# A change to a kernel

A Trainium2 kernel in raw Bass. Each change is traced through the code before it is run; then its result is given, and at the end why.

## The inputs

From the reference program:

~~~python
D_MODEL = 1024
BATCH = 1
SEQ = 512
DEPTH = 2
GRID_W = 64
CTX_LEN = 256
N_EVEN = (DEPTH + 1) // 2
N_ODD = DEPTH // 2
EPS = 1e-6
NA_HEADS = 8
NA_HEAD_DIM = 64
D_A = NA_HEADS * NA_HEAD_DIM
NA_WIN_H_MAX = 8
NA_WIN_W = 16
D_B = 512
CONV_WIDTH = 31
D_IN_AB = 3 * D_A + 2 * D_B
ML_HEADS = 8
ML_QK_DIM = 64
ML_V_DIM = 128
D_CQK = ML_HEADS * ML_QK_DIM
D_CV = ML_HEADS * ML_V_DIM
ML_SHORT_CONV = 5
ML_CHUNK = 128
D_IN_C = 2 * D_CQK + 2 * D_CV + 4 * ML_HEADS
ROPE_BASE = 10000.0
D_FF = ((math.ceil(8 * D_MODEL / 3) + 255) // 256) * 256
kernel_name = 'hybrid_na_conformer_mlstm_dit_block'
_drawn_inputs = setup_inputs
def setup_inputs(seed: int = 0) -> dict:
    key = jax.random.key(seed)
    ks = iter(jax.random.split(key, 40))
    nrm = lambda shape, s: jax.random.normal(next(ks), shape, jnp.float32) * s
    D = D_MODEL
    inp = {}
    inp['x'] = nrm((BATCH, SEQ, D), 1.0)
    inp['c'] = nrm((BATCH, D), 1.0)
    inp['ctx'] = nrm((BATCH, CTX_LEN, D), 1.0)
    inp['c_ctx'] = nrm((D,), 1.0)
    inp['ada_w'] = nrm((DEPTH, D, 6 * D), 0.5 * D ** -0.5)
    inp['ada_b'] = nrm((DEPTH, 6 * D), 0.02)
    inp['norm_mix_g'] = 1.0 + nrm((DEPTH, D), 0.02)
    inp['norm_ffn_g'] = 1.0 + nrm((DEPTH, D), 0.02)
    inp['ffn_w_gate'] = nrm((DEPTH, D, D_FF), D ** -0.5)
    inp['ffn_w_up'] = nrm((DEPTH, D, D_FF), D ** -0.5)
    inp['ffn_w_down'] = nrm((DEPTH, D_FF, D), D_FF ** -0.5)
    inp['ab_w_in'] = nrm((N_EVEN, D, D_IN_AB), D ** -0.5)
    inp['na_q_norm_g'] = 1.0 + nrm((N_EVEN, NA_HEAD_DIM), 0.02)
    inp['na_k_norm_g'] = 1.0 + nrm((N_EVEN, NA_HEAD_DIM), 0.02)
    inp['na_rpb'] = nrm((N_EVEN, NA_HEADS, 2 * NA_WIN_H_MAX - 1, 2 * NA_WIN_W - 1), 0.1)
    inp['conv_w'] = nrm((N_EVEN, CONV_WIDTH, D_B), CONV_WIDTH ** -0.5)
    inp['conv_b'] = nrm((N_EVEN, D_B), 0.02)
    inp['conv_ln_g'] = 1.0 + nrm((N_EVEN, D_B), 0.02)
    inp['conv_ln_b'] = nrm((N_EVEN, D_B), 0.02)
    inp['ab_w_out'] = nrm((N_EVEN, D_A + D_B, D), (D_A + D_B) ** -0.5)
    inp['ml_w_in'] = nrm((N_ODD, D, D_IN_C), D ** -0.5)
    inp['ml_conv_w'] = nrm((N_ODD, ML_SHORT_CONV, 2 * D_CQK), ML_SHORT_CONV ** -0.5)
    inp['ml_conv_b'] = nrm((N_ODD, 2 * D_CQK), 0.02)
    inp['ml_gate_b'] = jnp.concatenate([nrm((N_ODD, 2 * ML_HEADS), 0.1),
                                        3.0 + nrm((N_ODD, 2 * ML_HEADS), 0.5)], axis=-1)
    inp['ml_norm_g'] = 1.0 + nrm((N_ODD, D_CV), 0.02)
    inp['ml_w_out'] = nrm((N_ODD, D_CV, D), D_CV ** -0.5)
    return inp
def setup_inputs(seed=0):
    import zlib
    import numpy as np
    out = dict(_drawn_inputs(seed))
    spreads = {}
    factors = {'norm_mix_g': 8.0,
     'norm_ffn_g': 6.523,
     'na_q_norm_g': 8.0,
     'na_k_norm_g': 8.0,
     'na_rpb': 8.0,
     'conv_b': 8.0,
     'conv_ln_g': 24.254,
     'conv_ln_b': 25.829,
     'ml_conv_b': 64.0,
     'ml_norm_g': 64.0}
    for name, (base, spread) in spreads.items():
        noise = np.random.default_rng([zlib.crc32(name.encode()), seed]).standard_normal(out[name].shape)
        drawn = base * np.exp(spread * noise) if base else spread * noise
        out[name] = __import__('jax').numpy.asarray(drawn.astype(out[name].dtype))
    for name, factor in factors.items():
        out[name] = (out[name] * factor).astype(out[name].dtype)
    return out
~~~

## The kernel

This version passes the check below. Parts that the changes do not touch are left out, as marked.

~~~python
import concourse.bass as bass
from concourse import mybir
from contextlib import ExitStack
import numpy as np
D = 1024
KT = D // 128
LAT, CTX = 512, 256
T = LAT + CTX
F = 2816
FT = F // 128
GD_END = 20
GROUPS = ((0, 6), (6, 6), (12, 6), (18, 4))
# ... lines 13 to 51 left out
VSLOT = {1: 0, 2: 1, 3: 2, 5: 3, 6: 4, 0: 5, 4: 6}
VPIECES = ((1, 64, 128), (2, 192, 128), (3, 320, 128), (5, 512, 128), (6, 640, 128), (0, 0, 64), (4, 448, 64))
def key_blocks(t):
    out = [(5, 0, 128), (6, 128, 128)]
    if t < 4:
        n0 = 64 if t == 0 else 128
        n1 = 64 if t == 3 else 128
        out += sorted([(t, 256, n0), (t + 1, 256 + n0, n1)], key=lambda b: -b[2])
    return out
AB = tuple((x[0], int(x[1])) for x in "g0 u0 g1 u1 V0 q0 k0 g2 u2 V1 q1 k1 g3 u3 q2 k2 V2 q3 k3 V3".split())
AB_P = {x: p for p, x in enumerate(AB)}
AB_ROWS = tuple(R_V + hp if kind == "V" else R_AB + 4 * hp + "qkug".index(kind) for kind, hp in AB)
PRE = 10
NU = 24
SLOT_K = ((0, 3), (3, 6), (6, 8))
ADA_R = 16
TAIL = 17
# ... lines 69 to 92 left out
def program(nc, A, out):
# ... lines 94 to 96 left out
    with ctx:
        def sb(name, shape, dt=f32):
            return ctx.enter_context(nc.sbuf_tensor(name, shape, dt))
        def sem(name):
            return ctx.enter_context(nc.semaphore(name))
        X = sb("X", [128, KT, T])
        with nc.sbuf_tensor("h_early", [128, 2, KT * T], f32) as h_early:
# ... lines 104 to 121 left out
        with nc.sbuf_tensor("scr", [128, NSCR], f32) as scr:
# ... lines 123 to 128 left out
        PS = ctx.enter_context(nc.psum_tensor("PS", [128, 8, 512], f32))
# ... lines 130 to 150 left out
        ring, at = carve(scr, 0, 2, T)
        ring0 = adaw[:, :, :].rearrange("p a n -> p (a n)")[:, 0:2 * T].rearrange("p (a n) -> p a n", a=2)
        nacc, at = carve(scr, 9216, T)
        nrs, at = carve(scr, at, T)
        assert at <= NSCR
        sg, at = carve(scr, 0, T)
        ftmp, at = carve(scr, at, T)
        p1s, at = carve(scr, at, HALF)
        u2s, at = carve(scr, at, HALF)
        u3s, at = carve(scr, at, HALF)
        u4s, at = carve(scr, at, HALF)
        slot4_raw, at = carve(scr, at, 1024)
        adr_f, at = carve(scr, at, 384)
        assert at == SUM_AT
        tw_raw, at = carve(scr, at, 2, 2, 4 * HALF)
# ... lines 166 to 192 left out
        SPAN = LAT + CTX + 30
        glu0, at = carve(Xf, 0, SPAN + 30)
        glu1, at = carve(Xf, at, SPAN + 30)
        braw, at = carve(Xf, at, ROWS, 8, 32)
        vT, at = carve(Xf, at, T)
        adr_m, at = carve(Xf, at, 256)
        sq, at = carve(Xf, at, T)
# ... lines 200 to 202 left out
        convy012, at = carve(c_dn, 0, 3, SPAN)
        dg, at = carve(c_dn, at, 2, 2, 128)
        assert at <= 4 * T
        bx1, at = carve(c_up, 0, 448 + 512 + 448)
        sgm, at = carve(c_up, at, T)
        convy3, _ = carve(c_up, 4 * T - SPAN, SPAN)
        assert at <= 4 * T - SPAN
        convy = [convy012[:, 0], convy012[:, 1], convy012[:, 2], convy3]
        Vt, at = carve(scr, 0, 7, 512)
        bx0, at = carve(scr, at, 448 + 512 + 448)
        bx = (bx0, bx1)
        qBs, at = carve(scr, at, 2, T)
        kBs, at = carve(scr, at, 2, T)
        Pb, at = carve(scr, at, 2, 2, 512)
        PTs, at = carve(scr, at, 2, 512)
        atmp, at = carve(scr, at, 16)
        assert at <= NSCR, at
        BX = (0, 448, 960)
        lnt, at = carve(h_early[:, 0], 0, 4, T)
        lnm, at = carve(h_early[:, 0], at, T)
        lno, _ = carve(h_early[:, 1], 0, 2, T)
        hsum, at = carve(Xf, 0, CH, 8, 128)
        qkr, at = carve(Xf, at, 2, 2, LAT)
        assert at <= KT * T
        m_up, m_dn = c_early[:, 0], c_early[:, 1]
        vaug_0, at = carve(m_up, 0, 2, NC, 129)
        Sst_0, at = carve(m_up, at, 2, 6, 129)
        kw, at = carve(m_up, at, 2, NC, 128)
        vt_0, at = carve(m_up, at, T)
        qs, at = carve(m_up, at, LAT)
        assert at <= KT * T
        qpad, at = carve(m_dn, 0, LAT + 4)
        kpad, at = carve(m_dn, at, LAT + CTX + 8)
        ks, at = carve(m_dn, at, LAT + 4 + CTX)
        vt_1, at = carve(m_dn, at, T)
        assert at <= KT * T
        og = m_dn.rearrange("p (k t) -> p k t", k=KT)[:, :, 0:LAT]
        vaug_1, at = carve(scr, 0, 2, NC, 129)
        Sst_1, at = carve(scr, at, 2, 6, 129)
        Eb, at = carve(scr, at, LAT)
        Pm, at = carve(scr, at, 2, LAT)
        qi, at = carve(scr, at, 2, LAT)
        kqm, at = carve(scr, at, LAT)
        ib, at = carve(scr, at, LAT)
        rsel, at = carve(scr, at, LAT)
        mt, at = carve(scr, at, LAT)
        otmp, at = carve(scr, at, 2, LAT)
        sqd = [m_dn[:, 768 * (4 + c // 2) + 512 + 128 * (c % 2):768 * (4 + c // 2) + 640 + 128 * (c % 2)] for c in range(CH)]
        nga, at = carve(scr, at, 96)
        assert at <= 9216, at
        vaug, Sst, vt = (vaug_0, vaug_1), (Sst_0, Sst_1), (vt_0, vt_1)
        adf = adaw[:, :, :].rearrange("p a n -> p (a n)")
        gT, at = carve(adf, 0, T)
        ab0, at = carve(adf, at, 2 * NC, 8)
        lf, at = carve(adf, at, 2 * NC, 8)
        bb, at = carve(adf, at, 2, 96)
        ga, at = carve(adf, at, 96)
        gm8, at = carve(adf, at, 130)
        be8, at = carve(adf, at, 130)
        m8, at = carve(adf, at, 132)
        mB, at = carve(adf, at, 96)
        rcol, at = carve(adf, at, 96)
        ge, _ = carve(scr, 10752, 3, 96)
        gx, _ = carve(scr, 11040, 96)
        dcomb, at = carve(adf, at, 2, 6)
        den, at = carve(adf, at, 2, CH)
        ssq, at = carve(adf, at, 2, CH)
        gb = scr[:, 6912:6913]
        assert at <= 2048, at
        grows = scr[:, 9216:9824]
        cmrow, dM, nrow = grows[0:48, 0:256], grows[0:48, 256:352], grows[0:48, 352:608].rearrange("p (d n) -> p d n", d=2)
        eps, qg8 = sb("eps", [128, 1]), sb("qg8", [128, 1])
        wg_raw = scr[:, 6656:6912]
        wg_hi, wg_lo = (v[:, 6, 0:256].rearrange("p (k n) -> p k n", k=KT) for v in (c_hi, c_lo))
        s_raw = [sem("raw0_loaded"), sem("raw1_loaded")]
        s_hi, s_lo, s_gemm = sem("w_hi_ready"), sem("w_lo_ready"), sem("product_done")
        s_gf = [sem("psum0_free"), sem("psum1_free")]
        s_small, s_x, s_const = sem("small_loaded"), sem("x_loaded"), sem("const_loaded")
        s_trig = sem("trig_loaded")
        s_xp = [sem(f"x_part{i}_loaded") for i in range(4)]
        s_ada0 = [sem(f"ada_first{i}_loaded") for i in range(4)]
        s_adl = [sem("ada0_loaded"), sem("ada1_loaded")]
        s_adf = [sem(f"ada_ffn{i}_loaded") for i in range(3)]
        s_pw = [[sem(f"pair{e}_{c}_loaded") for c in "gu"] for e in range(2)]
        s_bh, s_bl, s_bp, s_sb = sem("block_hi_ready"), sem("block_lo_ready"), sem("block_done"), sem("weight_sum_ready")
        s_sn, s_g0, s_u0, s_u1 = sem("partial_copied"), sem("gate0_summed"), sem("up0_summed"), sem("up1_summed")
        s_u2, s_u3, s_u4, s_g1s = sem("sum2_ready"), sem("sum3_ready"), sem("sum4_ready"), sem("gate1_summed")
        s_s0, s_s1, s_f = sem("gate0_silu"), sem("gate1_silu"), sem("half_gated")
        s_tz, s_ty, s_ts = sem("h_whole_pool"), sem("h_whole"), sem("h_sum_ready")
        s_th, s_tl = [sem(f"h_sum{i}_hi") for i in range(4)], [sem(f"h_sum{i}_lo") for i in range(4)]
        s_b12 = sem("b12_read")
        s_sT, s_adm, s_mod, s_amod = sem("cond_ready"), sem("ada_product_done"), sem("mod_ready"), sem("amod_ready")
        s_sz, s_adr, s_ads = sem("cond_zeroed"), sem("ada_rows_copied"), sem("ada_sums_done")
        s_nsq, s_nss, s_nrs = sem("norm_square_ready"), sem("norm_sum_done"), sem("norm_rstd_ready")
        s_nln, s_nu, s_nacc = sem("norm_log_ready"), sem("norm_scaled_ready"), sem("norm_squares_added")
# ... lines 298 to 303 stand in the diff
        s_mx = sem("max_ready")
        s_Tr, s_PT, s_O, s_ahi, s_alo = (sem("probs_transposed"), sem("probsT_ready"), sem("attn_done"),
                                         sem("attn_hi_ready"), sem("attn_lo_ready"))
        s_conv = sem("conv_step")
        s_sc, s_sg = sem("qk_scaled"), sem("gate_sigmoid")
        s_lns, s_lnp, s_lna, s_lnd, s_cat = sem("ln_stat_done"), sem("ln_act"), sem("ln_rstd"), sem("ln_step"), sem("cat_ready")
        s_q8, s_eps, s_xpart = sem("gain_scaled"), sem("eps_set"), sem("x_latent_updated")
        s_rel = sem('relu_done')
        s_PTa, s_rr = sem("probsT_full_ready"), sem("rsum_inverse")
        s_spill, s_back = sem("x_spilled"), sem("x_back")
        s_gw, s_wgh, s_wgl, s_g1, s_g2 = sem("gatew_loaded"), sem("gatew_hi"), sem("gatew_lo"), sem("gate_pe"), sem("gate_dve")
        s_g3, s_fn = sem("gate_act"), sem("forget_negated")
        s_pad, s_mcv, s_sil, s_rot, s_rope = sem("padded"), sem("mconv_step"), sem("silu_ready"), sem("rot_done"), sem("rope_step")
        s_kT, s_kw, s_vt1, s_vtp, s_va = sem("k_transposed"), sem("kw_ready"), sem("vt_ready"), sem("vt_transposed"), sem("vaug_ready")
        s_su, s_st = sem("update_done"), sem("state_step")
        s_kq, s_rs2, s_R, s_E2, s_ib, s_qi = (sem("kq_done"), sem("rsel_ready"), sem("R_done"), sem("E_ready"),
                                              sem("inter_ready"), sem("qi_ready"))
        s_km, s_Pm, s_num, s_den, s_hs, s_ha = (sem("kqm_ready"), sem("pm_ready"), sem("num_done"), sem("den_step"),
                                                sem("head_out"), sem("head_sum"))
        s_rn, s_rna, s_hn = sem("rms_act"), sem("rms_dve"), sem("head_normed")
        s_hT, s_og, s_otmp, s_ohi, s_ocat = (sem("headT_done"), sem("o_sigmoid"), sem("o_tmp"), sem("o_hi"), sem("ocat_ready"))
        s_out = sem("out_stored")
        block = ctx.enter_context(nc.Block())
        NORM_T = (T, T, T, LAT)
        def norm_cols(w):
            return ((0, 0, LAT), (1, LAT, T)) if NORM_T[w] == T else ((0, 0, LAT),)
        def slot_free(engine, q, b):
            g = FIRST.index(q) if q in FIRST else None
            if b >= 5:
                engine.wait_ge(s_bp, 7 * q + b - 2)
            elif g is None:
                engine.wait_ge(s_bp, 7 * (q - 1) + (1, 2, 6, 7, 5)[b])
            elif b < 4:
                engine.wait_ge(s_gemm, R_F0 + 2 * PLAIN + 8 * g - (b < 2))
            else:
                engine.wait_ge(s_adm, 48 + 12 * g)
        @block.sync
        def _(sp):
            trig = CN["cos"][0]
            sp.dma_start(small[:], A["small"]).then_inc(s_small, 16)
            for i in range(4):
                sp.dma_start(X[:, 2 * i:2 * i + 2], A["xT"][:, 2 * i:2 * i + 2]).then_inc(s_xp[i], 16)
            sp.dma_start(const[:, 0:trig], A["const"][:, 0:trig]).then_inc(s_const, 16)
            for i in range(4):
                for c in range(2):
                    src = A["ada"][8 * c + 2 * i:8 * c + 2 * i + 2].rearrange("a p n -> p a n")
                    sp.dma_start(ada_w0[i][:, 2 * c:2 * c + 2], src).then_inc(s_ada0[i], 16)
                if i == 0:
                    for r in range(2):
                        sp.dma_start(raw[:, r], A["w"][AB_ROWS[r]]).then_inc(s_raw[r], 16)
            sp.dma_start(const[:, trig:NCN], A["const"][:, trig:NCN]).then_inc(s_trig, 16)
            for p in range(2, 20):
                sp.wait_ge(s_lo, p - 1)
                sp.dma_start(raw[:, p % 2], A["w"][AB_ROWS[p]]).then_inc(s_raw[p % 2], 16)
            with sp.Fori(10, R_F0 // 2 + PLAIN) as i:
                r = sp.snap(2 * i)
                for j in range(2):
                    src = A["w"][bass.ds(sp.snap(r + j), 1)].rearrange("a p n -> p (a n)")
                    sp.wait_ge(s_lo, r + (j - 1))
                    sp.dma_start(raw[:, j], src).then_inc(s_raw[j], 16)
            R = R_F0 + 2 * PLAIN
            for g in range(len(GROUPS)):
                for q in range(FIRST[g], PAIRS[g]):
                    for c in range(2):
                        if q == FIRST[g]:
                            sp.wait_ge(s_lo, R - 1 + c)
                        elif q == 1:
                            sp.wait_ge(s_adm, 48)
                        elif q == FIRST[g] + 1:
                            sp.wait_ge(s_adm, 48 + 12 * g)
                        else:
                            sp.wait_ge(s_bl, 7 * (q - 1))
                        sp.dma_start(chunk(q, c), A["w"][R + 2 * q + c]).then_inc(s_pw[q % 2][c], 16)
                for o in range(8):
                    if o < 2:
                        sp.wait_ge(s_bl, 7 * (PAIRS[g] - 1))
                    else:
                        sp.wait_ge(s_lo, R + o - 1)
                    sp.dma_start(raw[:, o % 2], A["w"][R + 2 * PAIRS[g] + o]).then_inc(s_raw[o % 2], 16)
                R += 8
            with sp.Fori(R_ML // 2, NP // 2) as i:
                r = sp.snap(2 * i)
                for j in range(2):
                    src = A["w"][bass.ds(sp.snap(r + (j + NR - NP)), 1)].rearrange("a p n -> p (a n)")
                    sp.wait_ge(s_lo, r + (j - 1))
                    sp.dma_start(raw[:, j], src).then_inc(s_raw[j], 16)
        @block.gpsimd
        def _(pool):
# ... lines 392 to 397 stand in the diff
            pool.wait_ge(s_braw, 256)
            pool.wait_ge(s_zero, 4)
            def masks(hp):
                if hp:
                    pool.wait_ge(s_mx, 8 * hp)
                for h in range(2):
                    H, b = 2 * hp + h, bx[h]
                    for kind, first, k0, k1, kb0, kn, keep in (
                            (0, 256, 8, 16, 8, 8, "low"), (0, 320, 16, 24, 16, 16, None), (0, 320, 24, 32, 16, 16, "high"),
                            (1, 256, 0, 16, 0, 16, "low"), (1, 384, 16, 32, 16, 16, "high"),
                            (2, 256, 0, 8, 0, 16, "low"), (2, 256, 8, 16, 0, 16, None), (2, 384, 16, 24, 16, 8, "high")):
                        dst = b[:, BX[kind] + first:BX[kind] + first + 8 * kn].rearrange("p (a k) -> p a k", a=8)
                        dst = dst[:, :, k0 - kb0:k1 - kb0]
                        src = braw[:, :, H, k0:k1]
                        if keep is None:
                            i = nc.gpsimd.tensor_copy(dst, src)
                        elif keep == "low":
                            i = nc.gpsimd.affine_select(out=dst, in_=src, compare_op=ALU.is_ge, fill=-BIG, base=8 * k0 + 7,
                                                        pattern=[[0, 8], [8, k1 - k0]], channel_multiplier=-1)
                        else:
                            i = nc.gpsimd.affine_select(out=dst, in_=src, compare_op=ALU.is_ge, fill=-BIG, base=120 - 8 * k0,
                                                        pattern=[[0, 8], [-8, k1 - k0]], channel_multiplier=1)
                        i.then_inc(s_bx, 1)
            for hp in range(4):
                masks(hp)
            pool.wait_ge(s_h, 16)
            for dst, (hi, lo) in ((b11, B11), (b21, B21)):
                nc.gpsimd.tensor_tensor(dst, hi.bitcast(f32), lo.bitcast(f32), ALU.add).then_inc(s_tz, 1)
            pool.wait_ge(s_h, 24)
            for v in (qpad[:, 0:2], qpad[:, LAT + 2:LAT + 4], kpad[:, 0:2], kpad[:, LAT + 2:LAT + 6], kpad[:, T + 6:T + 8],
                      gm8, gate_rows(be8, 0)[:, :, 1], gate_rows(be8, 72)[:, :, 0]):
                nc.gpsimd.memset(v, 0.0).then_inc(s_pad, 1)
            for v in (gate_rows(be8, 0)[:, :, 0], gate_rows(be8, 72)[:, :, 1]):
                nc.gpsimd.memset(v, -BIG).then_inc(s_pad, 1)
            for v in vaug:
                nc.gpsimd.memset(v[:, :, :, 128:129], 1.0).then_inc(s_pad, 1)
            pool.wait_ge(s_g2, GD_END)
            for n in range(16):
                hp, h, d = unit_of(n)
                H = 2 * hp + h
                if n:
                    pool.wait_ge(s_R, n)
                row = nrow[:, d, None, :].to_broadcast([48, CH, 128])
                at = 8 * gate_at(d, 0) + H
                pick = ident[0:48, at:at + 25:8][:, :, None].to_broadcast([48, CH, 128])
                nc.gpsimd.tensor_tensor(rsel[0:48].rearrange("p (c i) -> p c i", c=CH), row, pick, ALU.mult)\
                    .then_inc(s_rs2, 1)
        def split_hi(act, half, j, first=False):
            act.wait_ge(s_raw[j], 16 * half + 16)
            if not first:
                act.wait_ge(s_gemm, 2 * half + (j - 1))
            nc.scalar.activation(w_hi[:, j], raw[:, j].rearrange("p (k n) -> p k n", k=KT), ACT.Copy).then_inc(s_hi, 1)
        def split_lo(dve, half, j):
            dve.wait_ge(s_hi, 2 * half + (j + 1))
            nc.vector.tensor_tensor(w_lo[:, j], raw[:, j].rearrange("p (k n) -> p k n", k=KT),
                                    w_hi[:, j].bitcast(f32), ALU.subtract).then_inc(s_lo, 1)
        def block_hi(act, q, b):
# ... lines 455 to 459 left out
            nc.scalar.activation(SLOTS[BLOCK_SLOT[b]][0], block_raw(q, b), ACT.Copy).then_inc(s_bh, 1)
# ... lines 461 to 464 left out
        def product(pe, half, j, m_hi, m_lo, cols, k_tiles=KT, hidden=None, mark=None):
# ... lines 466 to 468 left out
            for k in range(k_tiles):
                if hidden and k >= k_tiles - 1:
                    pe.wait_ge(s_hid, hidden)
                for w, m in ((w_hi, m_hi), (w_hi, m_lo), (w_lo, m_hi)):
                    n += 1
                    for a, b in cols:
# ... lines 475 to 492 left out
        OT = [PS[:, 6 if U < TAIL or U == NU - 1 else 2 + U % 2, 0:128] for U in range(NU)]
# ... lines 494 to 516 left out
        def attn_views(c, U):
            hp, t = U // 6, U % 6
            if t < 4:
                dst = c[:, hp, 0:LAT].rearrange("p (r t c) -> p t c r", r=ROWS, t=4)[:, t]
                return dst, OT[U].rearrange("p (c r) -> p c r", c=16)
            return c[:, hp, LAT + 128 * (t - 4):LAT + 128 * (t - 3)], OT[U]
        def keys(U):
            return 256 + sum(b[2] for b in key_blocks(U % 6)[2:])
        def tmp(n, U, h=None):
# ... lines 526 to 529 left out
        def transpose_v(pe, i):
            evicted(pe, AB_P["V", i])
            for b, c, size in VPIECES:
                at = v_base(i) + 128 * VSLOT[b]
                last = nc.tensor.transpose(PSf[0:size, at:at + 128], vT[:, c:c + size], ident)
            last.then_inc(s_vX, 1)
        @block.scalar
        def _(act):
# ... lines 538 to 541 left out
            def norm_square(w, k):
                cols = NORM_T[w]
# ... lines 544 to 546 left out
                nc.scalar.activation(dst[:, 0:cols], X[:, k, 0:cols], ACT.Square).then_inc(s_nsq, 1)
            def norm_rstd(w):
                cols = NORM_T[w]
                act.wait_ge(s_nss, w + 1)
                nc.scalar.activation(nrs[:, 0:cols], SSN[w][:, 0:cols], ACT.Ln, scale=1.0 / D, bias=eps[:]).then_inc(s_nln, 1)
                act.wait_ge(s_nln, w + 1)
                nc.scalar.activation(nrs[:, 0:cols], nrs[:, 0:cols], ACT.Exp, scale=-0.5).then_inc(s_nrs, 1)
            def norm_hi(w, k):
                act.wait_ge(s_nu, 8 * w + k + 1)
                for n, (s, a, b) in enumerate(norm_cols(w)):
# ... lines 557 to 563 left out
            def ffn_first():
                R, half = R_F0, R_F0 // 2 + 1
                sums = [0]
                def sum_hi(i):
# ... lines 568 to 571 left out
                    nc.scalar.activation(SUMS[i][0], SUM_RAW[i], ACT.Copy).then_inc(s_th[i], 1)
# ... lines 573 to 576 left out
                def hidden_hi(f):
                    nc.scalar.activation(c_hi[:, f], ftmp, ACT.Copy).then_inc(s_hhi, 1)
# ... lines 579 to 591 left out
                def ada_copy(r):
                    act.wait_ge(s_adm, 51 + 3 * r)
                    nc.scalar.activation(adr_f, PS[:, 4, 0:384], ACT.Copy).then_inc(s_adr, 1)
# ... lines 595 to 607 left out
                for g, (f0, nf) in enumerate(GROUPS):
                    for q in range(FIRST[g], PAIRS[g]):
# ... lines 610 to 615 left out
                        nc.scalar.activation(p1s, partial(0), ACT.Copy).then_inc(s_sn, 1)
# ... lines 617 to 641 left out
                    for o in range(8):
                        if o and o % 2 == 0:
                            ada_next(4 * g + o // 2)
                        if g == 3 and o == 4:
                            act.wait_ge(s_gw, 32)
                            nc.scalar.activation(wg_hi.rearrange("p k n -> p (k n)"), wg_raw, ACT.Copy).then_inc(s_wgh, 1)
# ... lines 648 to 659 left out
            def ffn():
                R = R_F1
                def hidden(half, i):
# ... lines 663 to 667 left out
                    nc.scalar.activation(c_hi[:, bass.ds(i, 1), 0:LAT].rearrange("p a n -> p (a n)"),
                                         ftmp[:, 0:LAT], ACT.Copy).then_inc(s_hhi, 1)
                for g, (f0, nf) in enumerate(GROUPS):
# ... lines 671 to 709 left out
            for n in range(4):
# ... lines 711 to 713 left out
                nc.scalar.activation(adr_0[:, n % 2], PS[:, 6 + n % 2], ACT.Copy).then_inc(s_adr, 1)
# ... lines 715 to 722 left out
            def v_out(i):
# ... lines 724 to 729 left out
                nc.scalar.activation(vT[:, 0:64].rearrange("p (a c) -> p a c", a=8), gr[:, :, 0:8], ACT.Copy)
                for b in range(3):
                    nc.scalar.activation(vT[:, 64 + 128 * b:192 + 128 * b].rearrange("p (a c) -> p a c", a=8),
                                         gr[:, :, 8 + 16 * b:24 + 16 * b], ACT.Copy)
                nc.scalar.activation(vT[:, 448:512].rearrange("p (a c) -> p a c", a=8), gr[:, :, 56:64], ACT.Copy)
                nc.scalar.activation(vT[:, LAT:T], g[:, LAT:T], ACT.Copy).then_inc(s_gf[p % 2], 1)
            def q_out(p, hp):
                g, qB = ab_dst(p), qBs[:, hp % 2]
                evicting(act, p)
                if hp >= 2:
                    act.wait_ge(s_S, 6 * hp - 6)
                nc.scalar.activation(qB[:, 0:LAT].rearrange("p (c a) -> p a c", a=ROWS),
                                     g[:, 0:LAT].rearrange("p (a c) -> p a c", a=ROWS), ACT.Copy)
                nc.scalar.activation(qB[:, LAT:T], g[:, LAT:T], ACT.Copy).then_inc(s_gf[p % 2], 1)
            def k_out(p, hp):
                g, kB = ab_dst(p), kBs[:, hp % 2]
                gr = g[:, 0:LAT].rearrange("p (a c) -> p a c", a=ROWS)
                evicting(act, p)
                if hp >= 2:
                    act.wait_ge(s_S, 6 * hp - 6)
                for b, n in enumerate((8, 16, 16, 16, 8)):
                    c0 = (0, 8, 24, 40, 56)[b]
                    nc.scalar.activation(kB[:, KB_OFF[b]:KB_OFF[b] + 8 * n].rearrange("p (a c) -> p a c", a=ROWS),
                                         gr[:, :, c0:c0 + n], ACT.Copy)
                nc.scalar.activation(kB[:, LAT:T], g[:, LAT:T], ACT.Copy).then_inc(s_gf[p % 2], 1)
            def qk_square(p, m):
                src = (qBs, kBs)[m % 2][:, m // 2 % 2]
                evicted(act, p)
                if m:
                    act.wait_ge(s_sc, m)
                nc.scalar.activation(sq, src, ACT.Square).then_inc(s_sq, 1)
            def qk_rstd(m):
                act.wait_ge(s_ss, m + 1)
                nc.scalar.activation(sq, SSA if m < 2 else SSR, ACT.Ln, scale=1.0 / 64, bias=eps[:]).then_inc(s_ln, 1)
                act.wait_ge(s_ln, m + 1)
                nc.scalar.activation(sq, sq, ACT.Exp, scale=-0.5).then_inc(s_rs, 1)
            def g_out(p, hp):
                evicting(act, p)
                if hp:
                    evicted(act, AB_P["u", hp - 1])
                nc.scalar.activation(sgm, ab_dst(p), ACT.Copy).then_inc(s_gf[p % 2], 1)
            def g_sigmoid(p):
                evicted(act, p)
                nc.scalar.activation(sgm, sgm, ACT.Sigmoid).then_inc(s_sg, 1)
                nc.scalar.preload_act_table_set(LOG_EXP)
            def ab_out(p):
                kind, hp = kind_of(p)
                if kind in ("q", "k", "g"):
                    {"q": q_out, "k": k_out, "g": g_out}[kind](p, hp)
                if kind == "V":
                    v_out(hp)
            def ab_square(p):
                kind, hp = kind_of(p)
                if kind in ("q", "k"):
                    qk_square(p, 2 * hp + (kind == "k"))
            def exponentials(U):
                act.wait_ge(s_neg, U + 1)
                nk = keys(U)
                if U % 6 >= 4 and U >= 2:
                    act.wait_ge(s_Tr, U - 1)
                for h in (1, 0):
                    dst = Pb[:, U % 2, h, 0:nk]
                    src = dst if U % 6 < 4 else PS[:, 4 + h, 0:256]
                    nc.scalar.activation(dst, src, ACT.Exp, bias=tmp(1, U, h), accum_out=tmp(2, U, h)).then_inc(s_E, 1)
            def probs_out(U):
# ... lines 795 to 806 stand in the diff
                nc.scalar.activation(dst, src, ACT.Copy).then_inc(s_ahi, 1)
            def ada_round(r):
                for a in (16 + 2 * r, 17 + 2 * r):
                    ada_load(a)
            def ada_rows_out(r):
                act.wait_ge(s_adm, 16 + 2 * r + 2)
                if r:
                    act.wait_ge(s_ads, 4 + r)
                nc.scalar.activation(adr_m, PS[:, 3, 256:512], ACT.Copy).then_inc(s_adr, 1)
            split_next(2)
            ab_out(0)
            g_sigmoid(0)
            split_next(3)
            split_next(4)
            ab_out(2)
            g_sigmoid(2)
            split_next(5)
            split_next(6)
            ab_out(4)
            ada_round(0)
            split_next(7)
            ab_out(5)
            qk_square(5, 0)
            qk_rstd(0)
            split_next(8)
            ab_out(6)
            qk_square(6, 1)
            split_next(9)
            ab_out(7)
            qk_rstd(1)
            g_sigmoid(7)
            split_next(10)
            exponentials(0)
            for U in range(NU):
                a, b, a1, b2 = finished(U)
                if U == 0:
                    v_out(1)
                ab_out(b)
                if 1 <= U <= ADA_R:
                    ada_rows_out(U - 1)
                if U <= 15:
                    probs_out(U)
                if U + 1 < NU:
                    exponentials(U + 1)
                if U > 15:
                    probs_out(U)
                ab_square(b)
                for p in (a1, b2):
                    kind, hp = kind_of(p)
                    if kind in ("q", "k"):
                        qk_rstd(2 * hp + (kind == "k"))
                if U == 0:
                    split_next(11)
                if b is not None:
                    split_next(b + 2)
                if kind_of(a1)[0] == "g":
                    g_sigmoid(a1)
# ... lines 864 to 888 left out
            for i in range(4):
# ... lines 890 to 894 left out
                nc.scalar.activation(c_hi[:, 4 + i], lno[:, i % 2], ACT.Copy).then_inc(s_lna, 1)
# ... lines 896 to 904 left out
            def ml_out(i):
                act.wait_ge(s_gemm, R_ML + i + 1)
                src, hp, x = ml_psum(i), i // 4, i % 4
                if i >= 16:
                    nc.scalar.activation(og[:, i - 16], src, ACT.Copy).then_inc(s_gf[i % 2], 1)
                elif x == 0:
# ... lines 911 to 914 left out
                    nc.scalar.activation(qpad[:, 2:2 + LAT], src[:, 0:LAT], ACT.Copy).then_inc(s_gf[i % 2], 1)
                elif x == 1:
                    if hp:
                        act.wait_ge(s_mcv, 10 * hp)
                    nc.scalar.activation(kpad[:, 2:2 + LAT], src[:, 0:LAT], ACT.Copy)
                    nc.scalar.activation(kpad[:, LAT + 6:T + 6], src[:, LAT:T], ACT.Copy).then_inc(s_gf[i % 2], 1)
                else:
                    if hp:
                        act.wait_ge(s_vtp, 2 * hp + x - 3)
                    nc.scalar.activation(vt[x - 2], src, ACT.Copy).then_inc(s_gf[i % 2], 1)
# ... lines 925 to 929 left out
            def v_augmented(hp, h):
# ... lines 931 to 934 left out
                nc.scalar.activation(vaug[hp % 2][:, h, :, 0:128], src.rearrange("p (c v) -> p c v", c=NC), ACT.Copy)\
# ... lines 936 to 954 left out
            def head_norm(H):
# ... lines 956 to 965 left out
                for c in range(CH):
                    i = nc.scalar.activation(hsum[:, c, H], hsum[:, c, H], ACT.Copy, scale=sv[:, c:c + 1])
# ... lines 968 to 971 left out
            def o_hi(o):
                act.wait_ge(s_otmp, o + 1)
                nc.scalar.activation(c_hi[:, o, 0:LAT], otmp[:, o % 2], ACT.Copy).then_inc(s_ohi, 1)
# ... lines 975 to 1059 left out
        def _(dve):
            V = nc.vector
            def norm_add(w, k):
                cols = NORM_T[w]
# ... lines 1064 to 1066 left out
                V.tensor_tensor(nacc[:, 0:cols], nacc[:, 0:cols], norm_ring(w)[:, k % 2, 0:cols], ALU.add).then_inc(s_nacc, 1)
# ... lines 1068 to 1104 left out
            def ffn_first():
# ... lines 1106 to 1210 left out
                for g, (f0, nf) in enumerate(GROUPS):
# ... lines 1212 to 1274 left out
            def ffn():
# ... lines 1276 to 1285 left out
                for g, (f0, nf) in enumerate(GROUPS):
# ... lines 1287 to 1348 left out
            def v_in(i):
                at = v_base(i)
                dve.wait_ge(s_vX, i + 1)
                V.tensor_copy(Vt[:, 0:5, 128 * i:128 * i + 128],
                              PSf[:, at:at + 640].rearrange("p (b f) -> p b f", b=5)).then_inc(s_v, 1)
                V.tensor_copy(Vt[0:64, 5:7, 128 * i:128 * i + 128],
                              PSf[0:64, at + 640:at + 896].rearrange("p (b f) -> p b f", b=2)).then_inc(s_v, 1)
            cs = [0]
            def conv_steps(n):
                for _ in range(n):
# ... lines 1359 to 1381 left out
            def biased_max(U):
                hp, t, nk = U // 6, U % 6, keys(U)
                dve.wait_ge(s_S, U + 1)
                if t < 4:
# ... lines 1386 to 1389 left out
                    for h in (1, 0):
                        V.tensor_tensor_reduce(out=Pb[:, U % 2, h, 0:nk], in0=PS[:, 4 + h, 0:nk],
# ... lines 1392 to 1398 left out
            def normalise(U):
# ... lines 1400 to 1404 left out
                for h in (1, 0):
                    V.tensor_scalar(dg[:, U % 2, h], ident, tmp(3, U, h), None, ALU.mult).then_inc(s_Pn, 1)
            def attn_lo(U):
                dve.wait_ge(s_ahi, U + 1)
                dst, src = attn_views(c_lo, U)
                hi, _ = attn_views(c_hi, U)
# ... lines 1411 to 1417 left out
            dve.wait_ge(s_zero, 4)
# ... lines 1419 to 1523 left out
            def rope(hp):
                if hp:
                    dve.wait_ge(s_ha, 2 * hp - 1)
                for x, (y, bank, sc) in enumerate(((qs, 2, 0.125), (ks, 3, 1.0))):
# ... lines 1528 to 1723 left out
        def _(pe):
            MM = nc.tensor.matmul
            def norm_sum(w):
                pe.wait_ge(s_nacc, 6 * w + 6)
                for _, a, b in norm_cols(w):
                    MM(SSN[w][:, a:b], ones, nacc[:, a:b], start=True, stop=False)
                pe.wait_ge(s_nsq, 8 * w + 8)
                for _, a, b in norm_cols(w):
                    last = MM(SSN[w][:, a:b], ones, norm_ring(w)[:, 1, a:b], start=False, stop=True)
                last.then_inc(s_nss, 1)
            def first_pair(w, half, cols, k0=0, k1=KT):
# ... lines 1735 to 1742 left out
                for k, j in steps:
                    pe.wait_ge(s_h, 8 * w + k + 1)
                    for n, (x, m) in enumerate(((w_hi, h_hi), (w_hi, h_lo), (w_lo, h_hi))):
                        for a, b in cols[j]:
                            last = MM(G[j][:, a:b], x[:, j, k], m[:, k, a:b],
# ... lines 1748 to 1750 left out
            def ada_row(w, bank, q):
                for k in range(KT):
                    g = 32 * (k % 4)
                    last = MM(PS[g:g + 32, bank, 128 * q:128 * q + 128], sT[:, k], w[:, 128 * k:128 * k + 128],
                              start=(k < 4), stop=(k >= 4))
                last.then_inc(s_adm, 1)
            def ada_sums(adr, dst, nq=4):
                for q in range(nq):
                    last = MM(dst[:, 2 * q:2 * q + 2], adr[:, 128 * q:128 * q + 128], cn("fold"), start=True, stop=True)
                last.then_inc(s_ads, 1)
            def block(q, b):
# ... lines 1762 to 1772 left out
                for k in range(4):
                    for n, (x, m) in enumerate(((w_h, m_h), (w_h, m_l), (w_l, m_h))):
                        last = MM(partial(b), x[:, k], m[:, k], start=(k == 0 and n == 0), stop=(k == 3 and n == 2))
                last.then_inc(s_bp, 1)
            def ffn_first():
# ... lines 1778 to 1782 left out
                for g, (f0, nf) in enumerate(GROUPS):
# ... lines 1784 to 1800 left out
            def ffn():
                R = R_F1
                first_pair(3, R // 2, (ONLY, ONLY))
                for g, (f0, nf) in enumerate(GROUPS):
# ... lines 1805 to 1816 left out
            def cat_pair():
# ... lines 1818 to 1823 left out
                for k, j in steps:
# ... lines 1825 to 1828 left out
                    for n, (x, m) in enumerate(((w_hi, c_hi), (w_hi, c_lo), (w_lo, c_hi))):
                        for a, b in BOTH:
                            last = MM(G[j][:, a:b], x[:, j, k], m[:, k, a:b],
# ... lines 1832 to 1834 left out
            def gate_pair():
                steps = [(k, 0) for k in range(6)] + [(k, 1) for k in range(3)] + [(6, 0), (7, 0)] + [(k, 1) for k in range(3, 8)]
                for k, j in steps:
# ... lines 1838 to 1841 left out
                    for n, (x, m) in enumerate(((w_hi, c_hi), (w_hi, c_lo), (w_lo, c_hi))):
                        last = MM(G[j][:, 0:LAT], x[:, j, k], m[:, k, 0:LAT], start=(k == 0 and n == 0),
# ... lines 1844 to 1860 left out
                pe.wait_ge(s_ada0[n], 32)
                if n >= 2:
                    pe.wait_ge(s_adr, n - 1)
                for q in range(4):
                    ada_row(ada_w0[n][:, q], 6 + n % 2, q)
                if n == 0:
                    pe.wait_ge(s_nln, 1)
                if n >= 2:
                    pe.wait_ge(s_mod, n - 1)
                pe.wait_ge(s_adr, n + 1)
                ada_sums(adr_0[:, n % 2], ADP[n])
                if n:
                    first_pair(0, 0, (BOTH, BOTH), 2 * n - 2, 2 * n)
            first_pair(0, 0, (BOTH, BOTH), 6, 8)
            def ab_product(p, k0=0, k1=KT):
                dst = ab_dst(p)
                if k0 == 0:
                    pe.wait_ge(s_lo, p + 1)
                    if p >= 3:
                        evicted(pe, p - 3 if p < PRE else p - 1)
                for k in range(k0, k1):
                    for n, (w, m) in enumerate(((w_hi, h_hi), (w_hi, h_lo), (w_lo, h_hi))):
                        for a, b in BOTH:
                            last = MM(dst[:, a:b], w[:, p % 2, k], m[:, k, a:b],
                                      start=(k == 0 and n == 0), stop=(k == KT - 1 and n == 2))
                if k1 == KT:
                    last.then_inc(s_gemm, 1)
            def qk_sum(m):
                pe.wait_ge(s_sq, m + 1)
                for a, b in BOTH:
                    last = MM((SSA if m < 2 else SSR)[:, a:b], cn("pair"), sq[:, a:b], start=True, stop=True)
                last.then_inc(s_ss, 1)
            def scores(U):
                hp, t = U // 6, U % 6
                q, k = qBs[:, hp % 2], kBs[:, hp % 2]
                if t == 0:
                    pe.wait_ge(s_sc, 2 * hp + 2)
                if U:
                    if (U - 1) % 6 < 4:
                        pe.wait_ge(s_mx, biased_count(U - 1))
                    else:
                        pe.wait_ge(s_E, 2 * U)
                heads = (slice(0, 64), slice(64, 128))
                for h, hr in enumerate(heads):
                    last = MM(PS[:, 4 + h, 0:CTX], q[hr, 128 * t:128 * t + 128], k[hr, LAT:T], start=True, stop=True)
                if t < 4:
                    k0, k1 = KB_OFF[t], (KB_OFF + (LAT,))[t + 2]
                    for h, hr in enumerate(heads):
                        last = MM(PS[:, 4 + h, 256:256 + k1 - k0], q[hr, 128 * t:128 * t + 128], k[hr, k0:k1],
                                  start=True, stop=True)
                last.then_inc(s_S, 1)
            def transpose_probs(U):
                for h in (1, 0):
                    if U and h:
                        pe.wait_ge(s_PT, U)
                        pe.wait_ge(s_mod, 3 + min(U, ADA_R + 1))
# ... lines 1917 to 1939 stand in the diff
            transpose_v(pe, 0)
            ab_product(6, 0, 4)
            pe.wait_ge(s_v, 2)
            qk_sum(0)
            ab_product(6, 4, 8)
            ab_product(7)
            qk_sum(1)
            ab_product(8)
            scores(0)
            ab_product(9)
            evicted(pe, 8)
            for U in range(NU):
                if U + 1 < NU:
                    scores(U + 1)
                transpose_probs(U)
                a, b, a1, b2 = finished(U)
                m = vi = None
                for p in (a1, b2, AB_P["V", 1] if U == 1 else None):
                    kind, hp = kind_of(p)
                    if kind in ("q", "k"):
                        m = 2 * hp + (kind == "k")
                        pe.wait_ge(s_adr, 4 + min(U, ADA_R))
                        qk_sum(m)
                    if kind == "V":
                        vi = hp
                        pe.wait_ge(s_adr, 4 + min(U, ADA_R))
                        transpose_v(pe, vi)
                if U == 15:
                    pe.wait_ge(s_conv, 4 * TAPS)
                    evicted(pe, 19)
                    for i in range(4):
                        MM(PSf[:, 0:LAT], ones, convy[i][:, 0:LAT], start=(i == 0), stop=(i == 3))
                        last = MM(PSf[:, LAT:T], ones, convy[i][:, 542:798], start=(i == 0), stop=(i == 3))
                    last.then_inc(s_lns, 1)
                if U == 18:
                    pe.wait_ge(s_lnd, 8)
                    for i in range(4):
                        pe.wait_ge(s_lnp, 2 * i + 2)
                        for a, b in BOTH:
                            last = MM(PSf[:, a:b], ones, lnt[:, i, a:b], start=(i == 0), stop=(i == 3))
                    last.then_inc(s_lns, 1)
                part = slot_part(2 * U)
                if part:
                    ab_product(*part)
                attend(U)
                if 1 <= U <= ADA_R:
                    pe.wait_ge(s_adr, 4 + U)
                    ada_sums(adr_m, ADM, 2)
                if U < ADA_R:
                    if m is not None:
                        pe.wait_ge(s_ln, m + 1)
                    if vi is not None:
                        pe.wait_ge(s_v, 2 * vi + 2)
                    for a in (16 + 2 * U, 17 + 2 * U):
                        pe.wait_ge(s_adl[a % 2], 16 * ((a - 16) // 2) + 16)
                        ada_row(adaw[:, a % 2], 3, 2 + a % 2)
                part = slot_part(2 * U + 1)
# ... lines 1997 to 2002 left out
            def gate_logits(k):
                for n, (x, m) in enumerate(((wg_hi, h_hi), (wg_hi, h_lo), (wg_lo, h_hi))):
                    for a, b in BOTH:
                        last = MM(PSf[0:32, 2048 + a:2048 + b], x[:, k], m[:, k, a:b],
# ... lines 2007 to 2009 left out
            def first_ml(j, k):
                for n, (x, m) in enumerate(((w_hi, h_hi), (w_hi, h_lo), (w_lo, h_hi))):
                    for a, b in (ONLY, BOTH)[j]:
                        last = MM(G[j][:, a:b], x[:, j, k], m[:, k, a:b],
# ... lines 2014 to 2016 left out
            def gates_spread():
                pe.wait_ge(s_g3, 1)
                for c in range(NC):
                    for d in range(2):
                        at = 96 * d + 16 * gate_at(d, c)
                        pick = ident[0:32, 0:32].rearrange("p (a d h) -> p d a h", a=2, d=2)[:, d]
                        last = MM(PS[:, 6, at:at + 16].rearrange("p (a h) -> p a h", a=2), gT[0:32, 128 * c:128 * c + 128],
# ... lines 2024 to 2044 left out
            def ml_product(i, k0=0, k1=KT):
# ... lines 2046 to 2049 left out
                for k in range(k0, k1):
                    for n, (w, m) in enumerate(((w_hi, h_hi), (w_hi, h_lo), (w_lo, h_hi))):
                        for a, b in ONLY if i >= 16 or i % 4 == 0 else BOTH:
                            last = MM(dst[:, a:b], w[:, i % 2, k], m[:, k, a:b],
# ... lines 2054 to 2056 left out
            def rotate(hp):
# ... lines 2058 to 2062 left out
                for x, y in enumerate((qs, ks)):
                    MM(PS[:, 2 + x], cn("rot"), y[:, 0:LAT], start=True, stop=True).then_inc(s_rot, 1)
# ... lines 2065 to 2087 left out
            def updates(hp, d):
# ... lines 2089 to 2092 left out
                for i in range(NC - 1):
                    c = ORDER[d][i]
                    for h in range(2):
                        last = MM(PS[64 * h:64 * h + 64, 2 + i // 3, 129 * (i % 3):129 * (i % 3) + 129],
                                  kw[:, d, c, 64 * h:64 * h + 64], vaug[hp % 2][:, h, c], start=True, stop=True)
                last.then_inc(s_su, 1)
            def key_query(H):
# ... lines 2100 to 2104 left out
                for c in range(CH):
                    cc = slice(128 * c, 128 * c + 128)
                    last = MM(PS[:, 4, cc], qkr[hr, hp % 2, 1, cc], qkr[hr, hp % 2, 0, cc], start=True, stop=True)
                last.then_inc(s_kq, 1)
            def maxima(n):
# ... lines 2110 to 2112 left out
                MM(PS[:, 5], ones[0:48, :], rsel[0:48], start=True, stop=True).then_inc(s_R, 1)
            def outputs(n):
# ... lines 2115 to 2122 left out
                for c in range(CH):
                    cc = slice(128 * c, 128 * c + 128)
                    dst = PS[:, 6 + c // 2, 129 * (c % 2):129 * (c % 2) + 129]
                    MM(dst, qi[hr, n % 2, cc], Sst[hp % 2][hr, d, STEP[d][c]], start=True, stop=False)
                    last = MM(dst, Pm[:, n % 2, cc], vaug[hp % 2][:, h, c], start=False, stop=True)
# ... lines 2128 to 2140 left out
            MM(PS[:, 7, 0:48], cn("upto"), lff[:, 0:48], start=True, stop=True)
            MM(PS[:, 7, 48:96], cn("from"), lff[:, 48:96], start=True, stop=True)
            MM(PS[:, 7, 96:192], ones, lff, start=True, stop=True).then_inc(s_g1, 1)
            ml_product(2, 0, 2)
            pe.wait_ge(s_g2, 5)
            MM(PS[0:48, 4, 0:128], ga[:, 0:48], ident, start=True, stop=True)
            MM(PS[0:48, 4, 128:256], ga[:, 48:96], ident, start=True, stop=True).then_inc(s_g1, 1)
            ml_product(2, 2, 5)
            pe.wait_ge(s_g2, 8)
            MM(PS[:, 5, 0:96], ones[0:48, :], dM, start=True, stop=True)
            for d in range(2):
                last = MM(PS[:, 5, 96 + 48 * d:144 + 48 * d], cmrow[:, 128 * d:128 * d + 128], ident[0:48, 0:48],
# ... lines 2153 to 2156 left out
            for d in range(2):
                last = MM(PS[0:48, 4, 256 + 128 * d:384 + 128 * d], rcol[:, 48 * d:48 * d + 48], ident, start=True, stop=True)
# ... lines 2159 to 2284 left out
~~~

## The check

Each version is built for the chip and then run in the instruction-level simulator with its race detector on. The run must end, and the outputs must be finite and agree with the reference within bounds. A version can fail by a data race, a semaphore race, a deadlock, NaN or inf, wrong values, a read of memory that it has not written, or a refusal by the build. The simulator fills memory that was never written with NaN and refuses most reads of bytes that still belong to an earlier tile.

## Change 1, to the kernel above

~~~diff
--- before.py
+++ after.py
@@ -298,6 +298,7 @@
         s_nhi, s_h = sem("norm_hi_ready"), sem("h_ready")
         s_hhi, s_hid = sem("hidden_hi_ready"), sem("hidden_ready")
         s_braw, s_vX, s_v = sem("bias_loaded"), sem("v_transposed"), sem("v_ready")
+        s_vz = sem("v_rows_zero")
         s_zero, s_bx, s_pool = sem("zeroed"), sem("bias_masked"), sem("pool_step")
         s_sq, s_ss, s_ln, s_rs = sem("qk_square"), sem("qk_sum"), sem("qk_log"), sem("qk_rstd")
         s_S, s_neg, s_E, s_Pn = sem("scores_ready"), sem("neg_max_ready"), sem("exp_ready"), sem("probs_ready")
@@ -392,6 +393,9 @@
             pool.wait_ge(s_h, 8)
             for v in (glu0, glu1, bx0, bx1):
                 nc.gpsimd.memset(v, 0.0).then_inc(s_zero, 1)
+            pool.wait_ge(s_zero, 4)
+            nc.gpsimd.memset(Vt[64:128, 5:7], 0.0).then_inc(s_vz, 1)
+            pool.wait_ge(s_vz, 1)
             for c in range(16):
                 src = bass.AP(A["rpb"].tensor, 7 * 384 + 7 * 48 + 15 - c, [[384, 8], [-48, 64], [1, 32]])
                 pool.dma_start(braw[8 * c:8 * c + 8].rearrange("p a h k -> p (a h) k"), src).then_inc(s_braw, 16)
@@ -795,12 +799,8 @@
                 act.wait_ge(s_Tr, U + 1)
                 if U:
                     act.wait_ge(s_O, U)
-                blocks = key_blocks(U % 6)
-                full = sum(1 for b in blocks if b[2] == 128)
-                n = nc.scalar.activation(PTs[:, :, 0:128 * full], PS[:, 6:8, 0:128 * full], ACT.Copy)
-                if full < len(blocks):
-                    n = nc.scalar.activation(PTs[0:64, :, 384:512], PS[0:64, 6:8, 384:512], ACT.Copy)
-                n.then_inc(s_PT, 1)
+                cols = 128 * len(key_blocks(U % 6))
+                nc.scalar.activation(PTs[:, :, 0:cols], PS[:, 6:8, 0:cols], ACT.Copy).then_inc(s_PT, 1)
             def attn_hi(U):
                 act.wait_ge(s_O, U + 1)
                 dst, src = attn_views(c_hi, U)
@@ -1917,23 +1917,25 @@
                     elif U and U <= TAIL:
                         pe.wait_ge(s_alo, U)
                     pe.wait_ge(s_Pn, 2 * U + 2 - h)
-                    for n, (b, c, size) in enumerate(key_blocks(U % 6)):
-                        last = MM(PS[0:size, 6 + h, 128 * n:128 * n + 128], Pb[:, U % 2, h, c:c + size], dg[:, U % 2, h],
+                    for n, (b, c, _) in enumerate(key_blocks(U % 6)):
+                        last = MM(PS[:, 6 + h, 128 * n:128 * n + 128], Pb[:, U % 2, h, c:c + 128], dg[:, U % 2, h],
                                   start=True, stop=True)
                 last.then_inc(s_Tr, 1)
             def attend(U):
                 hp = U // 6
                 pe.wait_ge(s_PT, U + 1)
+                if U == 0:
+                    pe.wait_ge(s_vz, 1)
                 if U > TAIL:
                     pe.wait_ge(s_alo, U - 1)
                 if U == TAIL:
                     pe.wait_ge(s_v, 8)
                 blocks = key_blocks(U % 6)
-                for n, (b, _, size) in enumerate(blocks):
+                for n, (b, _, _) in enumerate(blocks):
                     for h in range(2):
                         f = 128 * hp + 64 * h
-                        last = MM(OT[U][64 * h:64 * h + 64], Vt[0:size, VSLOT[b], f:f + 64],
-                                  PTs[0:size, h, 128 * n:128 * n + 128], start=(n == 0), stop=(n == len(blocks) - 1))
+                        last = MM(OT[U][64 * h:64 * h + 64], Vt[:, VSLOT[b], f:f + 64],
+                                  PTs[:, h, 128 * n:128 * n + 128], start=(n == 0), stop=(n == len(blocks) - 1))
                 last.then_inc(s_O, 1)
             for p in range(2, 6):
                 ab_product(p)
~~~

### Trace

1. The hunks, in order.
 - Hunk 1 adds the semaphore `s_vz`.
 - Hunk 2 (GpSimd) adds a wait for `s_zero` 4, a memset of `Vt[64:128, 5:7]` that increments `s_vz`, and a wait for it ahead of the `braw` DMAs.
 - Hunk 3 (`probs_out`, ACT) replaces one or two copies from PSUM banks 6 and 7 to `PTs` by one copy over 128 partitions.
 - Hunk 4a (`transpose_probs`, PE) always takes 128 columns of `Pb` and writes 128 partitions of banks 6 and 7.
 - Hunk 4b (`attend`, PE) contracts over 128 rows of `Vt` and `PTs`, and waits for `s_vz` at U = 0.

2. Semaphore count. The printed list of semaphores stays under the 256 on the core, of which some are reserved. One more fits. `s_vz` has one increment, and two waits for value 1; no other increment can meet them.

3. `key_blocks` by hand.
 - t = 0: (5,0,128), (6,128,128), (1,320,128), (0,256,64).
 - t = 1: (5,0), (6,128), (1,256), (2,384), all 128.
 - t = 2: the same with 2 and 3.
 - t = 3: (5,0), (6,128), (3,256,128), (4,384,64).
 - t = 4, 5: the two context blocks.
 The short block is always at n = 3, so its columns are 384:512, and its `VSLOT` is 5 (block 0) or 6 (block 4). Those are exactly the slots that the memset fills in the upper rows.

4. Does the wider `Pb[:, U % 2, h, c:c + 128]` read something unwritten or out of bounds? For t = 0, c = 256 gives 256:384. `keys(0)` is 256 + 192 = 448, so all of it is written; the second half holds block 1's keys. For t = 3, c = 384 gives 384:512, the end of the 512 columns. `keys(3)` is 448, so 448:512 is not written by this unit.

5. Who wrote `Pb[:, 1, h, 448:512]` before U = 3? U = 3 uses parity 1, and so does U = 1, whose `keys` is 512: `biased_max(1)` writes `Pb[:, U % 2, h, 0:nk]`, then `exponentials(1)` exponentiates in place. The stale bytes are U = 1's exponentials, finite. The same holds for 9 after 7, 15 after 13 and 21 after 19, since six is even. U = 5 writes only 0:256, so nothing disturbs this. No NaN enters here.

6. Is that stale read ordered with its writers? On the earlier side, U = 1's exponentials were already read by `transpose_probs(1)`, which waits for `s_Pn` and precedes U = 3 on PE. On the later side, the next writer of 448:512 in parity 1 is `biased_max(7)`, which waits `s_S, U + 1` = 8. `scores(7)` is issued in the trip U = 6, after `transpose_probs(5)`, hence after the one for U = 3. The Trainium skill's TensorE page says matmuls start and complete in program order, so `s_S` at 8 implies that the read is over. Ordered on both sides.

7. Banks 6 and 7. The new bytes are partitions 64:128, columns 384:512, for t = 0 and 3. Could they hit a live value? Units t = 1 and 2 already write all 128 partitions there, and t = 0 and 3 already wrote partitions 0:64. A value over all partitions would have been spoiled before. Only data confined to the upper half would be newly exposed; the printed 64-row V transposes write `PSf[0:size, ...]`, the lower half. `ADM`'s address is left out, but the wait `s_mod, 3 + min(U, ADA_R + 1)` comes ahead of h = 1, the first transposes of the unit. The other guards cover whole banks: `s_PT` at U before h = 1, `s_alo` before h = 0. At U = 0 the first three blocks write these banks under the same order, so bank ownership is unchanged.

8. `probs_out`. `cols` is 512 for t < 4 and 256 for t = 4, 5. Source rows 0:128 are now all written by step 7's matmuls. ACT waits for `s_Tr` U + 1 before reading and for `s_O` U before overwriting `PTs`, so the former reader is done. There is one increment of `s_PT` per unit, as before. The form `PS[:, 6:8, 0:512]` is the one that t = 1 used. Legal: ACT reads PSUM, writes SBUF.

9. `attend` operands: stationary `Vt[:, slot, f:f + 64]` is 128 by 64, moving is 128 by 128, output is 64 partitions at 0 or 64, within one bank. Does the longer contraction add anything? For block 0, rows 64:128 of `PTs` hold block 1's probabilities a second time; for block 4 they hold stale exponentials times U = 3's diagonal. Both are finite, and meet zero rows of slots 5 and 6. The added terms are exact zeros, provided that the zeros survive.

10. Do the zeros survive? `v_in` writes `Vt[:, 0:5]` and `Vt[0:64, 5:7]` only, so the upper rows of slots 5 and 6 are never rewritten by it. The memset covers all 512 columns, so every `f = 128 * hp + 64 * h` is served. In scr, slots 5 and 6 are floats 2560 to 3584; `bx0` starts at 3584, so the mask writes miss them. `ring` ends at 1536, `nacc` starts at 9216. The FFN views (`u3s`, `u4s` and `slot4_raw`), `Sst_1` and `Eb` alias it, but belong to later phases, and already share scr with the live `Vt` slots and `bx0`.

11. Can the memset land on something still read? Some early buffers' homes, such as `adr_0` and `ada_w0`, are left out. The memset follows `s_h` 8, which marks all eight tiles of the first norm. The last of these needs the scale and shift from the fourth `ada_sums`, and PE completes in order, so the earlier matmuls' reads are finished. The ACT copies into `adr_0` precede those sums through `s_adr`. The memset of `bx0`, in the same scr, starts under the same wait.

12. Ordering and progress. The memset's reader waits at U = 0: `pe.wait_ge(s_vz, 1)`, ahead of the first `attend` matmul; slot 6 is first read at U = 3, later on PE. Pool's own waits, `s_zero` 4 and `s_vz` 1, depend only on memsets issued before them. The `braw` DMAs are merely delayed; nothing that the memset needs comes from PE's attention loop. No cycle. GpSimd writes SBUF at start partition 64, 64 rows, not PSUM: legal.

13. Weighing. The riskiest access is the `Pb` read of columns 448:512 at t = 3, closed by `keys(1)` = 512 in the same parity and by `s_S`. The zero rows are closed by `Vt[0:64, 5:7]` in `v_in` and by the `s_vz` wait. No fault was found; what remains is unseen aliasing in scr. The forecast is a pass.

Verdict before the run: it passes the check (chance of passing: 90 in 100).

### Result

The version passed the check. It also gave the right result on a Trainium2 chip.

## Why change 1 passed

A near version failed with a data race:

~~~text
RaceCondition: Serialization hazard (Pool instruction with Q7 core 0 writing SBUF partitions 64-79 then Pool instruction with Q7 core 4 writing SBUF partitions 64-79): the earlier instruction is Pool instruction #9 and engine Pool is only synchronized with Pool instructions through #8 when the current instruction issues; two Q7 cores both reading, or both writing, the same 16 SBUF partitions at the same time can corrupt data and hang the Pool engine (seen on trn2 hardware). Make the Pool engine wait for the earlier instruction's completion before it issues the current one.
Earlier instruction:
[cut]
~~~

From that version to this one:

~~~diff
--- before.py
+++ after.py
@@ -396,4 +396,5 @@
             pool.wait_ge(s_zero, 4)
             nc.gpsimd.memset(Vt[64:128, 5:7], 0.0).then_inc(s_vz, 1)
+            pool.wait_ge(s_vz, 1)
             for c in range(16):
                 src = bass.AP(A["rpb"].tensor, 7 * 384 + 7 * 48 + 15 - c, [[384, 8], [-48, 64], [1, 32]])
~~~

The weakest place is the new `nc.gpsimd.memset(Vt[64:128, 5:7], 0.0)` among Pool instructions that start at partition 0. Cores are counted from the operand's start partition, so in this memset core 0 writes partitions 64-79; in the full-height memsets before it and the masks after it, core 4 writes them. The Trainium skill says that consecutive Pool instructions are not a barrier between Q7 cores. The message adds the deciding rule: the earlier instruction must complete before another core makes the same kind of access, read or write, to the same 16 partitions; it names partitions, not addresses.

Two waits satisfy it: `pool.wait_ge(s_zero, 4)` before the memset, and `pool.wait_ge(s_vz, 1)` after it. The near version lacks only the second. Its message has core 0 writing 64-79, then core 4 writing 64-79, which fits the memset and, likely, the first `affine_select` of `masks`. `pool.wait_ge(s_braw, 256)` and the later `pool.wait_ge(s_zero, 4)` count other increments and say nothing of the memset.

The values hold because the upper rows of slots 5 and 6 stay zero: `v_in` writes only `Vt[0:64, 5:7]` there. Columns 448:512 of `Pb` at U = 3 hold finite exponentials from U = 1.

The trace in hindsight. The forecast was right. 

Steps 4, 5, 6, 9 and 10 decided the values: 448 keys at t = 3, 512 at U = 1, and zero rows at floats 2560 to 3584. Step 12 is incomplete: it treats the Pool waits on `s_zero` and `s_vz` only as a progress question and calls the memset legal by memory and start partition. It never asks which Q7 cores write partitions 64-79, the one risk that the near version met.

Steps 7 and 11 rest partly on left-out lines: the address of `ADM` and the homes of the early buffers. The result settles those aliasing doubts for the simulator, and the correct chip run found no harm there.

To carry over. When a Pool compute instruction starting at partition 64 is placed among ones starting at partition 0, check that Pool waits for completion on both sides of it, even where the bytes are disjoint.
